# A change to a kernel

A Trainium2 kernel in raw Bass. Each change is traced through the code before it is run; then its result is given, and at the end why.

## The inputs

From the reference program:

~~~python
D_MODEL = 1024
BATCH = 1
SEQ = 256
DEPTH = 2
CHUNK = 64
N_MIXERS = 2
GLA_HEADS = 4
GLA_DK = D_MODEL // 2
GLA_DV = D_MODEL
GLA_DK_HEAD = GLA_DK // GLA_HEADS
GLA_DV_HEAD = GLA_DV // GLA_HEADS
GLA_GATE_RANK = 16
GLA_GATE_TAU = 16.0
GLA_IN_WIDTH = 2 * GLA_DK + 2 * GLA_DV + GLA_GATE_RANK
ATT_HEADS = 16
ATT_HEAD_DIM = D_MODEL // ATT_HEADS
LEFT_CHUNKS = 8
BAND = (LEFT_CHUNKS + 1) * CHUNK
MAX_REL = 128
N_REL = 2 * MAX_REL + 1
D_FF = 4 * D_MODEL
DEEPNORM_ALPHA = (2.0 * DEPTH) ** 0.25
DEEPNORM_BETA = (8.0 * DEPTH) ** -0.25
LN_EPS = 1e-5
RMS_EPS = 1e-6
NEG_INF = -1e30
N_GLA_LAYERS = (DEPTH + 1) // 2
N_ATT_LAYERS = DEPTH // 2
DEPTH_2 = 1
POOL_WIDTH = D_MODEL // 2
POOL_GROUPS = 4
POOL_GROUP_DIM = POOL_WIDTH // POOL_GROUPS
POOL_WINDOWS = (2, 4, 8, 16)
N_HEADS = 8
HEAD_DIM = 64
ATTN_WIDTH = N_HEADS * HEAD_DIM
ROT_DIM = HEAD_DIM // 4
ROPE_THETA = 500000.0
IDX_HEADS = 8
IDX_DIM = 64
TOPK_MAX = 256
Q_BLOCK = 128
N_BRANCH = 2
D_FF_2 = 2816
def setup_inputs(seed=0):
    out = dict(first_inputs(seed))
    for name, value in second_inputs(seed + 1).items():
        if name != "x":
            out[name + "_2"] = value
    return out
def setup_inputs(seed=0):
    import zlib
    import numpy as np
    out = dict(_drawn_inputs(seed))
    spreads = {}
    factors = {'gla_b_gk': 4.377,
     'gla_g_norm': 6.865,
     'att_b_in': 4.776,
     'att_rel_bias': 4.151,
     'conv_b_2': 4.264}
    for name, (base, spread) in spreads.items():
        noise = np.random.default_rng([zlib.crc32(name.encode()), seed]).standard_normal(out[name].shape)
        drawn = base * np.exp(spread * noise) if base else spread * noise
        out[name] = __import__('jax').numpy.asarray(drawn.astype(out[name].dtype))
    for name, factor in factors.items():
        out[name] = (out[name] * factor).astype(out[name].dtype)
    return out
~~~

## The kernel

This version passes the check below. Parts that the changes do not touch are left out, as marked.

~~~python
from contextlib import ExitStack
import numpy as np
import concourse.bass as bass
from concourse import mybir
F32 = mybir.dt.float32
F32R = mybir.dt.float32r
I32 = mybir.dt.int32
ACT = mybir.ActivationFunctionType
ALU = mybir.AluOpType
AX = mybir.AxisListType
P = 128
D = 1024
KT = D // P
S = 256
# ... lines 15 to 25 left out
TAKEN = -3e38
POOL_WINDOWS = (2, 4, 8, 16)
ATT2_H = 8
IDX_H = 8
# ... lines 30 to 33 left out
FT2 = D_FF2 // P
CW = 2048
N_RAW, N_SPLIT, N_ADA_RING = 3, 3, 4
ADA_COLS = 6 * D
ADA_CHUNKS = KT * ADA_COLS // CW
HALF = 512
U_BUSY = 4
LINE, STAYING, MOVING = 256, 128, 64
ASIDE = 40
INDEX_W = 2 * HD + IDX_H
def chunk_sizes():
    full, out = CW, []
    out += [KT * P] + [full] * 16
    out += [full] * (2 * (D_FF // 256))
# ... lines 48 to 64 left out
W = {name: i for i, name in enumerate(USES)}
# ... lines 66 to 68 left out
VEC_PARTS = [("c", KT), ("b_ada", DEPTH * 48), ("ln_g", 4 * KT), ("ln_b", 4 * KT), ("b_gk", 4),
             ("g_norm", 8), ("att_b", 24), ("pool_scale", 4), ("norm_mix", 8), ("norm_ffn", 8),
             ("conv_b", 2 * FT2), ("conv_w", 3 * 2 * FT2), ("norm_final", 8)]
VEC = {}
_at = 0
for _name, _n in VEC_PARTS:
    VEC[_name] = _at
# ... lines 76 to 82 stand in the diff
        self.sem, self.n = sem, 0
    def of(self, ins):
        ins.then_inc(self.sem, 1)
        self.n += 1
        return self.n
def build(nc, weights, ada, vecs, x_in, x_rows, ln_rows, final_row, w_gk2, rel_bias, pool_w, rope, pool_count, out):
    with ExitStack() as ctx:
        def sb(name, shape, dt=F32):
            return ctx.enter_context(nc.sbuf_tensor(name, shape, dt))
        def sem(name):
            return ctx.enter_context(nc.semaphore(name))
# ... lines 94 to 104 left out
        ada_raw = [sb(f"ada_raw{i}", [P, CW]) for i in range(N_ADA_RING)]
        c_row = sb("c_row", [P, D])
# ... lines 107 to 111 left out
        act_hi = sb("act_hi", [P, KT, S], F32R)
        act_lo = sb("act_lo", [P, KT, S], F32R)
        vec = sb("vec", [P, N_VEC])
        mods.append(sb("mods1", [P, 48]))
        norm_scale = sb("norm_scale", [P, 2, KT])
# ... lines 117 to 145 left out
        ps = ctx.enter_context(nc.psum_tensor("ps", [P, 8, 512], F32))
        work = [ps[:, b, :] for b in range(2)]
        y_acc = ps[:, 2:6, :].rearrange("p a (b n) -> p (a b) n", b=2)
        def v_of(name, n=0):
            return vec[:, VEC[name] + n:VEC[name] + n + 1]
        def mod(layer, which, n=None):
            if n is None:
                return mods[layer][:, which * KT:(which + 1) * KT]
            return mods[layer][:, which * KT + n:which * KT + n + 1]
        def bank(w):
            return work[w % 2]
# ... lines 157 to 160 left out
        def turned_tile(at, t, k):
            if at in BY_HALF:
                return ps[:, TURN_BANKS[at][2 * t + k // 4], k % 4 * P:(k % 4 + 1) * P]
            return ps[:, TURN_BANKS[at][k // 2], k % 2 * S + t * P:k % 2 * S + (t + 1) * P]
        def turned_pair(at, k):
            return ps[:, TURN_BANKS[at][k // 2], k % 2 * S:(k % 2 + 1) * S]
# ... lines 167 to 267 left out
        MLPS = ((D_FF // 256, 2, J_MLP0, "up0_", 0), (D_FF // 256, 2, J_MLP1, "up1_", 16), (FT2, 1, J_CONV, "cv", 32))
        def up_chunk(m, i):
            n = MLPS[m][0]
            return MLPS[m][2] + (2 * n - 4 if i == n - 1 else max(2 * i - 1, 0))
        def up_use(m, i):
            return W[f"{MLPS[m][3]}{i}"]
# ... lines 274 to 277 left out
        u_summed, u_mods, q1_in, mods_in = (sem(n) for n in ("u_summed", "u_mods", "q1_in", "mods_in"))
# ... lines 279 to 287 left out
        lo_full = [sem(f"lo_full{i}") for i in range(N_SPLIT)]
        chunk_done = sem("chunk_done")
        bank_free = [sem(f"bank_free{i}") for i in range(2)]
        ada_used, gates_in, gates_out = sem("ada_used"), sem("gates_in"), sem("gates_out")
        consts_in, gla_consts_in, zeros_in = sem("consts_in"), sem("gla_consts_in"), sem("zeros_in")
        act_step, dve_step, pool_step = sem("act_step"), sem("dve_step"), sem("pool_step")
        scale_in, hi_in, cast_in, lo_in, x_in_place = (sem(n) for n in ("scale_in", "hi_in", "cast_in", "lo_in", "x_in_place"))
        c_exp, c_done, c_summed, c_row_in, y_bank, normed, act_normed, shift_in, x_turned, v_done, ss_in, var_in, row_pow, full_in = (
# ... lines 296 to 327 left out
        ROOT_AT, SHIFT_AT = (0, 2, 4, 6, 10, 12), (0, 2, 4)
        def y_ready(at, t, n):
            if t == n == 1:
                return chunk_done, TAILS[at][1] + 1
# ... lines 332 to 337 stand in the diff
            return act_normed, 3 * at + (3 if t else n + 1)
        def sync_program(e):
            e.dma_start(vec[:, :], vecs).then_inc(vec_in, 16)
            e.dma_start(dev[:, :, :], x_in).then_inc(x_arrived, 16)
            e.dma_start(g_w2[:, :], w_gk2).then_inc(w2_in, 16)
            for j, size in enumerate(SIZES):
                if j < N_RAW:
                    if j:
                        e.wait_ge(ada_used, 1 + j)
                else:
                    if j == N_RAW:
                        e.wait_ge(ada_used, KT - 1)
                    e.wait_ge(lo_full[j % N_SPLIT], (j - N_RAW) // N_SPLIT + 1)
                e.dma_start(weight_raw[j % N_RAW][:, 0:size], weights[j, :, 0:size]).then_inc(raw_full[j % N_RAW], 16)
                if j == J_GLA + 5:
# ... lines 353 to 358 left out
        def tensor_program(e):
            def mm(o, a, b, start=False):
                return e.matmul(o, a, b, start=start, stop=False, skip_group_check=True)
# ... lines 362 to 364 left out
                def at(n, k):
                    c = slice(n * P, (n + 1) * P)
                    start = fresh and k == 0 and outs[n][1] not in [b for _, b in outs[:n]]
                    if token_major:
                        a, al, b, bl = m_hi[:, k, c], m_lo[:, k, c], wh[:, k, :], wl[:, k, :]
                        return outs[n][0], (a, b), (al, b), (a, bl), start
                    a, al, b, bl = wh[:, k, c], wl[:, k, c], m_hi[:, k, :], m_lo[:, k, :]
                    return outs[n][0], (a, b), (a, bl), (al, b), start
                return at
            def chunk(j, outs, m_hi, m_lo, nk=KT, wide=256, ready=None):
                at = products(j, outs, m_hi, m_lo, nk, wide, True, False)
                e.wait_ge(hi_full[j % N_SPLIT], j // N_SPLIT + 1)
                for n in range(len(outs)):
                    for k in range(nk):
                        o, one, two, _, start = at(n, k)
                        if ready and n == 0:
                            e.wait_ge(*ready(k))
                        mm(o, *one, start=start)
                        mm(o, *two)
                e.wait_ge(lo_full[j % N_SPLIT], j // N_SPLIT + 1)
                for n in range(len(outs)):
                    for k in range(nk):
# ... lines 387 to 406 stand in the diff
                ts, c = slice(t * P, (t + 1) * P), slice(n * HALF, (n + 1) * HALF)
                for k in range(nk):
                    b = w[:, k, c]
                    if lo and j in MOVED and k == nk - 1 and n == 1:
                        b = weight_lo[j % N_SPLIT][:, nk * D - HALF + ASIDE:nk * D + ASIDE]
                    last = mm(y_of(at, t, n), m_hi[:, k0 + k, ts], b, start=fresh and not lo and k == 0)
                    if not lo:
                        mm(y_of(at, t, n), m_lo[:, k0 + k, ts], w[:, k, c])
                return last
            def row_half(j, at, t, m_hi, m_lo, k0, nk, fresh):
                e.wait_ge(hi_full[j % N_SPLIT], j // N_SPLIT + 1)
                for n in range(2):
                    rows_of(j, at, t, n, m_hi, m_lo, k0, nk, fresh, False)
                e.wait_ge(lo_full[j % N_SPLIT], j // N_SPLIT + 1)
# ... lines 421 to 480 left out
            def v_half(j, t, w, ready=None, turn_at=None):
                ts = slice(t * P, (t + 1) * P)
                e.wait_ge(*emptied(w))
                for c in range(2):
# ... lines 485 to 487 left out
                    e.wait_ge(hi_full[(j + c) % N_SPLIT], (j + c) // N_SPLIT + 1)
                    for k in range(4):
                        if ready:
                            e.wait_ge(*ready(4 * c + k))
                        mm(bank(w), act_hi[:, 4 * c + k, ts], wh[:, k, :], start=(c == k == 0))
                        mm(bank(w), act_lo[:, 4 * c + k, ts], wh[:, k, :])
                    e.wait_ge(lo_full[(j + c) % N_SPLIT], (j + c) // N_SPLIT + 1)
                    for k in range(4):
                        last = mm(bank(w), act_hi[:, 4 * c + k, ts], wl[:, k, :])
                    if t:
                        last.then_inc(chunk_done, 1)
                if t == 0:
                    last.then_inc(v_done, 1)
            def keep_busy(use, n):
                e.wait_ge(*emptied(W[use]))
                for _ in range(n):
                    e.matmul(bank(W[use])[:, 0:P], ones_sq[:, :], ident[:, :], start=True, stop=True, skip_group_check=True)
            def mixer_values(j):
# ... lines 506 to 517 stand in the diff
                    for k in range(4):
                        last = mm(bank(W[f"mv{t}"]), act_hi[:, 4 * c + k, ts], ws[c][1][:, k, :])
                    return last
                e.wait_ge(*emptied(W["mv0"]))
# ... lines 522 to 533 stand in the diff
                return [(bank(w)[:, i * S:(i + 1) * S], w % 2) for i in range(n)]
            def y_tiles(first, n):
                return [(y_acc[:, first + i, :], 2 + (first + i) // 2) for i in range(n)]
            def project(j, w):
                e.wait_ge(*emptied(w))
                chunk(j, work_tiles(w), act_hi, act_lo)
            def first_mods(f):
                slot = f % N_ADA_RING
                raw = ada_raw[slot][:, 0:D].rearrange("p (k n) -> p k n", k=KT)
                e.wait_ge(ada_full[slot], 16 * (f // N_ADA_RING + 1))
                if f >= 2:
                    e.wait_ge(u_mods, f - 1)
                for k in range(KT):
                    last = mm(ps[:, 6 + f % 2, 0:P], raw[:, k, :], c_act[:, k:k + 1].broadcast_to([P, P]), start=(k == 0))
                last.then_inc(u_summed, 1)
            def first_chunk(j, outs, wide, tiles):
# ... lines 550 to 552 left out
                for k in tiles:
                    e.wait_ge(lo_in, LO_U + k + 1)
                    for n in range(len(outs)):
                        o, one, two, three, start = at(n, k)
# ... lines 557 to 566 left out
            for _ in range(U_BUSY):
                e.matmul(ps[:, 5, 0:P], ones_sq[:, :], ident[:, :], start=True, stop=True, skip_group_check=True)
            first = ((0, work_tiles(W["gk"], 1), P), (1, work_tiles(W["q0"]), 256),
                     (2, [(q1_ps[:, n, :], 4) for n in range(2)], 256))
            for f in range(4):
                first_mods(f)
            first_mods(4)
            first_chunk(*first[0], range(3))
            first_mods(5)
            first_chunk(*first[0], (3,))
            first_chunk(*first[1], range(2))
            first_mods(6)
            first_chunk(*first[0], (4,))
            first_chunk(*first[1], range(2, 5))
            first_mods(7)
            first_chunk(*first[0], (5,))
            first_chunk(*first[1], (5,))
            first_chunk(*first[2], range(6))
            for c in first:
                first_chunk(*c, (6, 7)).then_inc(chunk_done, 1)
            e.wait_ge(*evacuated(W["gk"]))
            e.wait_ge(w2_in, 16)
# ... lines 589 to 680 left out
            out0_half(0, 1).then_inc(chunk_done, 1)
# ... lines 682 to 685 left out
            out0_half(1, 1).then_inc(chunk_done, 1)
            gla_turn(3)
            tail(0, [((lo_in, LO_GLA + 2 * h + 2), gla_hi, gla_lo, 2 * h) for h in (2, 3)], 2)
            e.wait_ge(lo_in, LO_GLA + KT)
            turn(0, 0)
            keep_busy("up0_0", 10)
            turn(0, 1)
            keep_busy("up0_0", 5)
            def up_down(m, at):
                n_blocks, tiles, _, _, h0 = MLPS[m]
                def down(i):
# ... lines 697 to 703 stand in the diff
                    project(up_chunk(m, i), up_use(m, i))
                project(up_chunk(m, n_blocks - 1), up_use(m, n_blocks - 1))
                down(n_blocks - 3)
                if m == 2:
                    last_tail([((hid_lo_in, h0 + i + 1), hid_hi[m][i % 2], hid_lo[m][i % 2])
                               for i in (n_blocks - 2, n_blocks - 1)])
                else:
                    tail(at + 1, [((hid_lo_in, h0 + i + 1), hid_hi[m][i % 2], hid_lo[m][i % 2], 0)
                                  for i in (n_blocks - 2, n_blocks - 1)], tiles)
# ... lines 713 to 901 left out
            for h in range(2):
# ... lines 903 to 906 left out
                chunk(J_MERGE + 2 * h, y_tiles(0, 4), m_mix_hi, m_mix_lo, nk=4, wide=512,
                      ready=(lambda k: (mix_lo_in, k + 1)) if h == 0 else None)
# ... lines 909 to 912 left out
                chunk(J_MERGE + 2 * h + 1, y_tiles(4, 4), m_o_hi, m_o_lo, nk=4, wide=512,
                      ready=(lambda k: (att_out, k + 1)) if h == 0 else None)
# ... lines 915 to 925 left out
        def scalar_program(e):
            own = Steps(act_step)
            def split_hi(j):
                r, h, size = j % N_RAW, j % N_SPLIT, SIZES[j]
                e.wait_ge(raw_full[r], 16 * (j // N_RAW + 1))
                if j >= N_SPLIT:
                    e.wait_ge(chunk_done, j - N_SPLIT + 1)
                e.activation(weight_hi[h][:, 0:size], weight_raw[r][:, 0:size], ACT.Copy).then_inc(hi_full[h], 1)
            def evacuate(j, w, dst, src, scale=1.0):
                e.wait_ge(chunk_done, j + 1)
                e.activation(dst, src, ACT.Copy, scale=scale).then_inc(bank_free[w % 2], 1)
            def modulation(at, k):
                if at < 3:
                    return norm_scale[:, 0, k:k + 1], norm_scale[:, 1, k:k + 1], ACT.Identity
                return v_of("norm_mix" if at == 3 else "norm_ffn", k), 0.0, ACT.Copy
            def input_hi(at):
                for k in range(KT):
                    if k % 4 == 0:
                        e.wait_ge(x_turned, 4 * at + 3 + k // 4)
                    scale, bias, func = modulation(at, k)
                    if k % 4 < 2:
                        e.activation(act_hi[:, k, :], turned_pair(at, k), func, bias=bias, scale=scale).then_inc(hi_in, 1)
                        e.activation(square[:, k, :], turned_pair(at, k), func, bias=bias, scale=scale).then_inc(hi_in, 1)
# ... lines 949 to 954 stand in the diff
                for k in range(4):
                    src = turned_tile(at, t, k)
                    scale, bias, func = modulation(at, k)
                    e.activation(act_hi[:, k, ts], src, func, bias=bias, scale=scale).then_inc(hi_in, 1)
                    if t:
                        e.wait_ge(lo_in, LO_AT[at] + k + 1)
                    e.activation(full[:, k, :], src, func, bias=bias, scale=scale).then_inc(hi_in, 1)
                for k in range(4, KT):
                    e.wait_ge(full_in, FULL_AT[at] + 4 * t + k - 3)
                    e.activation(act_hi[:, k, ts], full[:, k, :], ACT.Copy).then_inc(hi_in, 1)
            def norm_rows(at, t, n):
                z = dev_rows[:, t, n * HALF:(n + 1) * HALF]
                e.wait_ge(shift_in, SHIFT_AT[at] + t + 1)
                e.activation(z, z, ACT.Identity, bias=row_root[:, t, 2:3],
                             scale=row_root[:, t, 1:2]).then_inc(act_normed, 1)
# ... lines 970 to 978 left out
            for k in range(KT):
                scale, bias = norm_scale[:, 0, k:k + 1], mod(0, 0, k)
# ... lines 981 to 1120 left out
            def att_exp1(h):
                for a, cols in ((0, slice(0, P)), (1, slice(P, 3 * P))):
                    x = 2 * h + a
                    e.wait_ge(s_max, x + 1)
                    e.activation(at_s[h % 2][:, cols], at_s[h % 2][:, cols], ACT.Exp, bias=at_stat[:, 0, x:x + 1],
                                 accum_out=at_stat[:, 1, x:x + 1]).then_inc(s_exp, 1)
            def att_exp(n, h, s, st):
                e.wait_ge(s_max, 2 * n + 1)
                e.activation(s[h % 2][:, 0:P], s[h % 2][:, 0:P], ACT.Exp, bias=st[h % 2][:, 0:1],
                             accum_out=st[h % 2][:, 2:3]).then_inc(s_exp, 1)
                e.wait_ge(s_max, 2 * n + 2)
                e.activation(s[h % 2][:, P:3 * P], s[h % 2][:, P:3 * P], ACT.Exp, bias=st[h % 2][:, 1:2],
                             accum_out=st[h % 2][:, 3:4]).then_inc(s_exp, 1)
# ... lines 1134 to 1139 left out
            def att_out_hi(n):
                e.wait_ge(o_turned, n + 1)
                e.activation(at_hi[:, n, :], ps[:, 6 + n % 2, S:2 * S], ACT.Identity,
                             bias=v_of("att_b", 16 + n)).then_inc(cast_in, 1)
# ... lines 1144 to 1171 left out
            input_hi(2)
            mlp(1)
            def row_squares(at, t, n):
                e.wait_ge(x_added, 4 * (at - 3) + 2 * t + n + 1)
                e.activation(junk[:, 2 * t + n, :], res[:, t, n * HALF:(n + 1) * HALF], ACT.Square,
                             scale=D ** -0.5, accum_out=square_sum[:, t, n:n + 1]).then_inc(ss_in, 1)
            split_hi(HELD[3])
            for n in range(2):
# ... lines 1180 to 1190 stand in the diff
            split_hi(J_MIX + 4)
            e.wait_ge(chunk_done, J_MIX + 3)
            e.activation(m_ik[:, :], bank(W["idx"])[:, 0:S], ACT.Copy).then_inc(ik_in, 1)
            e.activation(m_iw_rows[0:IDX_H, :], bank(W["idx"])[0:IDX_H, S:2 * S], ACT.Copy,
                         scale=IDX_H ** -0.5).then_inc(bank_free[W["idx"] % 2], 1)
# ... lines 1196 to 1203 left out
            def index_relu(h):
# ... lines 1205 to 1207 left out
                e.activation(relu_tmp[h % 2], ps[:, 2 + h % 4, 0:3 * P], ACT.Relu, scale=HD ** -0.5).then_inc(idx_relu, 1)
# ... lines 1209 to 1224 left out
            for h in range(ATT2_H):
# ... lines 1226 to 1229 left out
                if h in (4, 5):
                    e.wait_ge(pool_mm, h - 3)
                    e.wait_ge(roped, 21)
                    for g in (2 * (h - 4), 2 * (h - 4) + 1):
                        e.activation(m_mix_hi[:, g, :], bank(W[f"pool{h - 4}"])[:, g % 2 * S:(g % 2 + 1) * S], ACT.Copy,
                                     scale=v_of("pool_scale", g)).then_inc(mix_hi_in, 1)
# ... lines 1236 to 1246 left out
            for h in range(2):
                split_hi(J_MERGE + 2 * h + 2)
                split_hi(J_MERGE + 2 * h + 3)
                for i in range(2):
                    c = slice(4 * h + 2 * i, 4 * h + 2 * i + 2)
                    e.wait_ge(merge_sum, 2 * h + i + 1)
                    e.wait_ge(chunk_done, J_MERGE)
                    e.activation(act_hi[:, c, :], dev[:, c, :], ACT.Copy).then_inc(merge_cast, 1)
            for i in range(3):
                split_hi(J_OUT2 + 2 + i)
            for n in range(2):
                row_squares(4, 0, n)
            row_squares(4, 1, 0)
            for n in range(2):
# ... lines 1261 to 1267 stand in the diff
                e.wait_ge(chunk_done, up_chunk(2, i) + 1)
                if i >= 2:
                    e.wait_ge(hid_lo_in, 32 + i - 1)
                for x in range(2):
                    col = FT2 * x + i
                    e.activation(cv[p][:, x, :], halves(w)[:, x, :], ACT.Identity, bias=v_of("conv_b", col),
                                 scale=v_of("conv_w", 2 * 2 * FT2 + col)).then_inc(conv_in, 1)
                if mid is not None:
# ... lines 1276 to 1279 left out
                if i >= 2:
                    e.wait_ge(chunk_done, down_chunk(2, i - 2) + 1)
# ... lines 1282 to 1298 left out
        def vector_program(e):
            own = Steps(dve_step)
            def split_lo(j, part=0, parts=1):
# ... lines 1302 to 1310 left out
                ins = e.tensor_tensor(weight_lo[h][:, a + at:b + at], weight_raw[r][:, c], weight_hi[h][:, c].bitcast(F32),
# ... lines 1312 to 1315 left out
            def ada_chunk():
                n = ada_at[0]
                ada_at[0] += 1
                (layer, which), q, slot = MODS[(n - KT) // 4], (n - KT) % 4, n % N_ADA_RING
                e.wait_ge(ada_full[slot], 16 * (n // N_ADA_RING + 1))
                e.wait_ge(c_row_in, 1)
                for x in range(2):
                    raw, col = ada_raw[slot][:, x * D:(x + 1) * D], KT * which + 2 * q + x
                    ins = e.scalar_tensor_tensor(out=raw, in0=raw, scalar=1.0, in1=c_row[:, :], op0=ALU.mult, op1=ALU.mult,
                                                 accum_out=mods[layer][:, col:col + 1])
                ins.then_inc(ada_used, 1)
            def add_bias(layer, which, kinds=1):
                w, b = kinds * KT, VEC["b_ada"] + 48 * layer + KT * which
                m = mods[layer][:, KT * which:KT * which + w]
                e.wait_ge(ada_used, mods_end(layer, which + kinds - 1))
                e.tensor_tensor(m, m, vec[:, b:b + w], ALU.add).then_inc(mods_in, 1)
            def gate_columns(at):
# ... lines 1333 to 1335 left out
                e.wait_ge(ada_used, mods_end(layer, which))
                e.scalar_tensor_tensor(out=m, in0=m, scalar=1.0, in1=vec[:, b:b + KT], op0=ALU.add,
                                       op1=ALU.add).then_inc(gates_in, 1)
            def first_input():
                def feature_sums(f):
                    slot = f % N_ADA_RING
                    e.wait_ge(ada_full[slot], 16 * (f // N_ADA_RING + 1))
                    raw = ada_raw[slot][:, D:2 * D]
                    e.scalar_tensor_tensor(out=raw, in0=raw, scalar=1.0, in1=c_row[:, :], op0=ALU.mult, op1=ALU.mult,
                                           accum_out=mod(0, 1, f)).then_inc(ada_used, 1)
                def mods_of_tile(f):
                    b = VEC["b_ada"] + f
                    e.wait_ge(ada_used, f + 1)
                    e.scalar_tensor_tensor(out=norm_scale[:, 0, f:f + 1], in0=mod(0, 1, f), scalar=1.0,
                                           in1=vec[:, b + KT:b + KT + 1], op0=ALU.add, op1=ALU.add).then_inc(u_scale, 1)
                    e.wait_ge(u_summed, f + 1)
                    e.tensor_tensor(mod(0, 0, f), ps[:, 6 + f % 2, 0:1], vec[:, b:b + 1], ALU.add).then_inc(u_mods, 1)
                def residue(f):
                    e.wait_ge(hi_in, 2 * f + 2)
                    e.tensor_tensor(act_lo[:, f, :], square[:, f, :], act_hi[:, f, :].bitcast(F32),
                                    ALU.subtract).then_inc(lo_in, 1)
                e.wait_ge(c_row_in, 1)
                for f in range(KT):
                    feature_sums(f)
                    if f:
                        residue(f - 1)
                    mods_of_tile(f)
                    if f in (2, 4, 6):
# ... lines 1364 to 1374 stand in the diff
                        e.wait_ge(hi_in, HI_AT[at] + k // 4 * 6 + 2 * (k % 4) + 2)
                    else:
                        e.wait_ge(hi_in, HI_AT[at] + k // 4 * 6 + k % 4 + 3)
                        e.wait_ge(full_in, FULL_AT[at] + k // 4 * 2 + k % 4 - 1)
                    e.tensor_tensor(act_lo[:, k, :], square[:, k, :], act_hi[:, k, :].bitcast(F32),
                                    ALU.subtract).then_inc(lo_in, 1)
                if at < 3:
                    e.wait_ge(scale_in, at + 1)
                for a in (0, 4):
                    if a and between:
                        between()
                    e.wait_ge(x_turned, 4 * at + 3 + a // 4)
                    for k in (a + 2, a + 3):
                        full_value(at, k, square[:, k, :], turned_pair(at, k))
                    for k in range(a, a + 4):
                        residue(k)
            def input_lo_half(at, t, between=None):
                ts = slice(t * P, (t + 1) * P)
                if t == 0 and at < 3:
                    e.wait_ge(scale_in, at + 1)
                def residue(k):
                    e.wait_ge(hi_in, HI_AT[at] + 12 * t + (2 * k + 2 if k < 4 else k + 5))
                    if k >= 4:
                        e.wait_ge(full_in, FULL_AT[at] + 4 * t + k - 3)
                    e.tensor_tensor(act_lo[:, k, ts], full[:, k, :], act_hi[:, k, ts].bitcast(F32),
                                    ALU.subtract).then_inc(lo_in, 1)
                for k in range(4):
                    residue(k)
                    if k == 0:
                        e.wait_ge(x_turned, 4 * at + 2 * t + 2)
                    if t:
                        e.wait_ge(hi_in, HI_AT[at] + k + 9)
                        e.wait_ge(lo_in, LO_AT[at] + k + 5)
                    full_value(at, k + 4, full[:, k + 4, :], turned_tile(at, t, k + 4))
                if between:
                    between()
                for k in range(4, KT):
                    residue(k)
# ... lines 1413 to 1422 left out
            def ln_part(at, t, n, between=None):
# ... lines 1424 to 1427 left out
                ins = e.tensor_tensor(z, y_of(at, t, n), gate_row(at)[:, n * HALF:(n + 1) * HALF], ALU.mult)
# ... lines 1429 to 1473 left out
            def residual(idx):
# ... lines 1475 to 1479 left out
                for t in range(ST):
                    e.wait_ge(dve_step, i[t])
                    e.scalar_tensor_tensor(out=res[:, t, :], in0=row_b[:, :], scalar=ALPHA, in1=res[:, t, :], op0=ALU.mult,
                                           op1=ALU.add).then_inc(x_in_place, 1)
            def square_root(at, t):
                e.wait_ge(ss_in, 4 * (at - 3) + 2 * t + 2)
                e.tensor_scalar(row_root[:, t, 2:3], square_sum[:, t, 0:1], square_sum[:, t, 1:2], RMS_EPS, ALU.add,
                                ALU.add).then_inc(var_in, 1)
# ... lines 1488 to 1491 left out
            def add_part(at, t, n):
                c = slice(n * HALF, (n + 1) * HALF)
                e.wait_ge(*y_ready(at, t, n))
                e.tensor_tensor(res[:, t, c], y_of(at, t, n), res[:, t, c], ALU.add).then_inc(x_added, 1)
            e.wait_ge(c_exp, 1)
            n = own.of(e.tensor_scalar(c_act[:, :], c_act[:, :], 1.0, None, ALU.add))
            e.wait_ge(dve_step, n)
            n = own.of(e.reciprocal(c_act[:, :], c_act[:, :]))
            e.wait_ge(dve_step, n)
            e.tensor_tensor(c_act[:, :], c_act[:, :], vec[:, VEC["c"]:VEC["c"] + KT], ALU.mult).then_inc(c_done, 1)
            ada_at[0] = KT
            first_input()
            split_lo(3)
            ada_chunk()
            e.wait_ge(gate_done, 1)
            for h in range(GLA_H):
                e.tensor_scalar(g_la[:, h * S:(h + 1) * S], gate_ps[:, h, :], v_of("b_gk", h), None,
                                ALU.add).then_inc(gate_read, 1)
            ada_chunk()
            split_lo(4)
            e.wait_ge(gate_read, GLA_H)
            e.wait_ge(log_gate, 1)
            n = own.of(e.scalar_tensor_tensor(out=g_en[:, :], in0=g_la[:, :], scalar=0.0, in1=g_e[:, :], op0=ALU.min,
                                              op1=ALU.subtract))
            e.wait_ge(dve_step, n)
            e.wait_ge(gla_consts_in, 10)
            e.tensor_tensor_scan(out=g_la[:, :], data0=g_scan, data1=g_en[:, :], initial=0.0, op0=ALU.mult,
                                 op1=ALU.add).then_inc(cum_in, 1)
            cum4 = g_la[:, :].rearrange("p (c t) -> p c t", t=CHUNK)
            e.wait_ge(cum_in, 1)
            e.tensor_tensor(g_qn[:, :, :].rearrange("p h (c t) -> p (h c) t", t=CHUNK),
                            cum4[:, :, CHUNK - 1:CHUNK].broadcast_to([P, GLA_H * NCH, CHUNK]), cum4,
                            ALU.subtract).then_inc(end_in, 1)
# ... lines 1525 to 1762 left out
            input_lo(2)
            split_lo(HELD[2])
            mlp(1)
            ln_variance(0, [ln_part(3, 0, n) for n in range(2)])
# ... lines 1767 to 1777 stand in the diff
                a, b = rope_tmp[0][:, 0:m, :], rope_tmp[1][:, 0:m, :]
                cb, sb_ = (v.unsqueeze(1).broadcast_to([P, m, S]) for v in (cos_t, sin_t))
                e.wait_ge(*at)
                e.wait_ge(tables_in[0], 16)
# ... lines 1782 to 1785 left out
                e.tensor_tensor(b, ps[:, 7, 0:m * S].rearrange("p (a t) -> p a t", a=m), sb_, ALU.mult).then_inc(roped, 1)
                e.wait_ge(roped, 3 * n + 2)
                e.tensor_tensor(x, a, b, ALU.add).then_inc(roped, 1)
            def index_sum(h):
                e.wait_ge(idx_relu, h + 1)
                e.wait_ge(iw_in, 1)
                for a, cols in ((0, slice(0, P)), (1, slice(P, 3 * P))):
                    rel, w = relu_tmp[h % 2][:, cols], m_iw[:, a, h:h + 1]
                    if h == 0:
                        ins = e.tensor_scalar(m_score[:, cols], rel, w, None, ALU.mult)
                    else:
                        e.wait_ge(idx_sum, 2 * (h - 1) + a + 1)
                        ins = e.scalar_tensor_tensor(out=m_score[:, cols], in0=rel, scalar=w, in1=m_score[:, cols],
# ... lines 1799 to 1801 left out
            def top(n):
                for i in range(top_at[0], top_at[0] + n):
# ... lines 1804 to 1808 left out
                    if i // 2 % 2 == 0:
                        ins = e.max(m_top[:, a, :], m_score[:, cols])
                    else:
                        ins = e.match_replace(m_score[:, cols], m_top[:, a, :], m_score[:, cols], TAKEN)
# ... lines 1813 to 1858 left out
            def pool_residue(half):
                for i in range(2):
# ... lines 1861 to 1865 left out
                    ins = e.tensor_scalar(pool_scaled, bank(W[f"pool{half}"])[:, i * S:(i + 1) * S], v_of("pool_scale", g), None,
# ... lines 1867 to 1894 left out
            for h in range(2):
# ... lines 1896 to 1906 left out
                for i, c in enumerate(cs):
                    e.wait_ge(att_gated, 2 * h + i + 1)
                    e.tensor_tensor(dev[:, c, :], dev[:, c, :], square[:, c, :], ALU.add).then_inc(merge_sum, 1)
                for i, c in enumerate(cs):
                    e.wait_ge(merge_cast, 2 * h + i + 1)
                    e.wait_ge(merge_sum, 2 * h + i + 1)
                    e.tensor_tensor(act_lo[:, c, :], dev[:, c, :], act_hi[:, c, :].bitcast(F32),
                                    ALU.subtract).then_inc(merged, 1)
# ... lines 1915 to 1918 left out
                add_part(4, 0, n)
            add_part(4, 1, 0)
            square_root(4, 0)
# ... lines 1922 to 1928 stand in the diff
                b = halves(w)
                def tap(n, x):
                    return v_of("conv_w", 2 * FT2 * n + FT2 * x + i)
                if half_lo is not None:
                    split_lo(half_lo, 0, 2)
                e.wait_ge(conv_in, 2 * i + 2)
                steps = [own.of(e.scalar_tensor_tensor(
                    out=cv[p][:, x, 1:S], in0=b[:, x, 0:S - 1], scalar=tap(1, x), in1=cv[p][:, x, 1:S], op0=ALU.mult,
                    op1=ALU.add)) for x in range(2)]
                e.wait_ge(dve_step, steps[0])
                e.scalar_tensor_tensor(out=cv[p][:, 0, 2:S], in0=b[:, 0, 0:S - 2], scalar=tap(0, 0),
                                       in1=cv[p][:, 0, 2:S], op0=ALU.mult, op1=ALU.add).then_inc(conv_tap, 1)
                e.wait_ge(dve_step, steps[1])
                e.scalar_tensor_tensor(out=cv[p][:, 1, 2:S], in0=b[:, 1, 0:S - 2], scalar=tap(0, 1),
                                       in1=cv[p][:, 1, 2:S], op0=ALU.mult, op1=ALU.add).then_inc(bank_free[w % 2], 1)
# ... lines 1944 to 1986 left out
        def gpsimd_program(e):
            own = Steps(pool_step)
            loaded = [0]
            def load_ada(n=1):
                for i in range(loaded[0], min(loaded[0] + n, DEPTH * ADA_CHUNKS)):
                    if i >= N_ADA_RING:
                        e.wait_ge(ada_used, i - N_ADA_RING + 1)
                        if i < KT + N_ADA_RING:
                            e.wait_ge(u_summed, i - N_ADA_RING + 1)
                    if i == KT:
                        e.wait_ge(ada_full[(KT - 1) % N_ADA_RING], 16 * ((KT - 1) // N_ADA_RING + 1))
                    e.dma_start(ada_raw[i % N_ADA_RING][:, :], ada[i]).then_inc(ada_full[i % N_ADA_RING], 16)
                    loaded[0] = i + 1
            def head_power(h):
                e.wait_ge(o_squared, 2 * h + 2)
                n = own.of(e.tensor_tensor(head_sum[:, h, :], head_sum[:, h, :], rms_eps[:, :], ALU.add))
# ... lines 2003 to 2145 left out
        def _(e):
# ... lines 2147 to 2149 left out
def _weights(a):
# ... lines 2151 to 2193 left out
    out = np.zeros((len(parts), P, CW), np.float32)
    for j, x in enumerate(parts):
        assert x.shape[1] == SIZES[j], (j, x.shape, SIZES[j])
        out[j, :, :x.shape[1]] = x
    return out
def _ada(w):
    t = w.reshape(DEPTH, KT, P, 6, D)
    shift, scale = t[0, :, :, 0].reshape(KT, P, KT, P), t[0, :, :, 1].reshape(D, KT, P)
    shift = shift.transpose(2, 1, 0, 3).reshape(KT, P, D)
    out = [np.concatenate([shift, scale.transpose(1, 2, 0)], 2)]
    for layer, which in MODS:
        x = t[layer, :, :, which]
        if (layer, which) in GATE_MODS:
            x = x.reshape(D, P, KT).transpose(2, 1, 0)
        else:
            x = x.reshape(D, KT, P).transpose(1, 2, 0)
        out.append(x.reshape(4, 2, P, D).transpose(0, 2, 1, 3).reshape(4, P, CW))
    return np.ascontiguousarray(np.concatenate(out))
def _cols(v):
    return np.ascontiguousarray(v).reshape(-1, P).T
# ... lines 2214 to 2230 left out
def kernel(**inputs):
# ... lines 2232 to 2235 left out
    vec = np.concatenate([
# ... lines 2237 to 2266 left out
~~~

## The check

Each version is built for the chip and then run in the instruction-level simulator with its race detector on. The run must end, and the outputs must be finite and agree with the reference within bounds. A version can fail by a data race, a semaphore race, a deadlock, NaN or inf, wrong values, a read of memory that it has not written, or a refusal by the build. The simulator fills memory that was never written with NaN and refuses most reads of bytes that still belong to an earlier tile. The race detector takes semaphore waits and drains, with what follows from them, as order. Queue order serves between TensorE's matmuls and transposes, except in the row-tile case below; on another engine it does not order a compute instruction's write after an earlier compute instruction's read, whatever the distance. It also counts as data races, when nothing orders them, two engines on one PSUM bank and 32-partition quadrant, reads included; two matmuls from different row tiles of one tiling mode into one bank and quadrant; and two Pool instructions in which different Q7 cores both read or both write the same 16 partitions, the cores being counted from each operand's start partition. A wait on an engine's compute instruction covers its earlier compute instructions. Most reads of SBUF or PSUM bytes last written under another tensor's name are refused, padding included.

## Change 1, to the kernel above

~~~diff
--- before.py
+++ after.py
@@ -76,7 +76,8 @@
     _at += _n
 N_VEC = _at
 LO_U, LO_GLA, LO_LN0, LO_LN1, LO_ATT, LO_LN2, LO_MIX, LO_FFN = 0, 8, 16, 24, 40, 48, 56, 72
-LO_AT, HI_AT, FULL_AT = (LO_LN0, LO_LN1, LO_LN2, LO_MIX, LO_FFN), (16, 28, 52, 64, 88), (0, 4, 12, 16, 24)
+LO_AT, HI_AT, FULL_AT = (LO_LN0, LO_LN1, LO_LN2, LO_MIX, LO_FFN), (16, 28, 52, 64, 80), (0, 4, 12)
+MIX_FIRST = 6
 HELD = (J_MLP0 + 1, J_ATT + 1, J_MLP1 + 1, J_MIX + 1, J_CONV + 1)
 class Steps:
     def __init__(self, sem):
@@ -332,6 +333,10 @@
             return y_bank, 3 * at + 2 * t + n + 1
         def x_ready(at, t=0):
             return lambda k: (lo_in, LO_AT[at] + KT * t + k + 1)
+        def hi_ready(at, t=0):
+            if at >= 3:
+                return lambda k: (hi_in, HI_AT[at] + KT * t + k + 1)
+            return lambda k: (hi_in, HI_AT[at] + k // 4 * 6 + (2 * (k % 4) + 1 if k % 4 < 2 else k % 4 + 3))
         def rows_normed(at, t, n):
             if t == 1 and n == 0:
                 return normed, at + 1
@@ -387,20 +392,22 @@
                         o, _, _, three, _ = at(n, k)
                         last = mm(o, *three)
                 last.then_inc(chunk_done, 1)
-            def chunk_by_k(j, w, ready):
+            def chunk_by_k(j, w, hi, lo):
                 e.wait_ge(*emptied(w))
                 at = products(j, work_tiles(w), act_hi, act_lo, KT, 256, True, False)
                 e.wait_ge(hi_full[j % N_SPLIT], j // N_SPLIT + 1)
+                e.wait_ge(lo_full[j % N_SPLIT], j // N_SPLIT + 1)
                 for k in range(KT):
-                    e.wait_ge(*ready(k))
+                    e.wait_ge(*hi(k))
                     for n in range(2):
-                        o, one, two, _, start = at(n, k)
+                        o, one, _, three, start = at(n, k)
                         mm(o, *one, start=start)
-                        mm(o, *two)
-                e.wait_ge(lo_full[j % N_SPLIT], j // N_SPLIT + 1)
-                for n in range(2):
-                    for k in range(KT):
-                        last = mm(at(n, k)[0], *at(n, k)[3])
+                        mm(o, *three)
+                for k in range(KT):
+                    e.wait_ge(*lo(k))
+                    for n in range(2):
+                        o, _, two, _, _ = at(n, k)
+                        last = mm(o, *two)
                 last.then_inc(chunk_done, 1)
             def rows_of(j, at, t, n, m_hi, m_lo, k0, nk, fresh, lo):
                 w = (weight_lo if lo else weight_hi)[j % N_SPLIT][:, 0:nk * D].rearrange("p (k n) -> p k n", k=nk)
@@ -506,12 +513,17 @@
                 ws = [[x[(j + c) % N_SPLIT][:, 0:CW].rearrange("p (k n) -> p k n", k=4) for x in (weight_hi, weight_lo)]
                       for c in range(2)]
                 def high(t, c):
-                    ts, ready = slice(t * P, (t + 1) * P), x_ready(3, t)
+                    ts = slice(t * P, (t + 1) * P)
                     e.wait_ge(hi_full[(j + c) % N_SPLIT], (j + c) // N_SPLIT + 1)
                     for k in range(4):
-                        e.wait_ge(*ready(4 * c + k))
+                        e.wait_ge(*hi_ready(3, t)(4 * c + k))
                         mm(bank(W[f"mv{t}"]), act_hi[:, 4 * c + k, ts], ws[c][0][:, k, :], start=(c == k == 0))
-                        mm(bank(W[f"mv{t}"]), act_lo[:, 4 * c + k, ts], ws[c][0][:, k, :])
+                def residues(t, tiles):
+                    ts = slice(t * P, (t + 1) * P)
+                    for k in tiles:
+                        e.wait_ge(*x_ready(3, t)(k))
+                        last = mm(bank(W[f"mv{t}"]), act_lo[:, k, ts], ws[k // 4][0][:, k % 4, :])
+                    return last
                 def low(t, c):
                     ts = slice(t * P, (t + 1) * P)
                     e.wait_ge(lo_full[(j + c) % N_SPLIT], (j + c) // N_SPLIT + 1)
@@ -522,12 +534,15 @@
                 high(0, 0)
                 low(0, 0)
                 high(0, 1)
-                keep_busy("mv1", 6)
+                residues(0, range(MIX_FIRST))
                 turn(3, 1)
-                keep_busy("mv1", 3)
+                residues(0, range(MIX_FIRST, KT))
+                keep_busy("mv1", 2)
                 high(1, 0)
-                low(1, 0).then_inc(chunk_done, 1)
+                low(1, 0)
                 high(1, 1)
+                residues(1, range(4)).then_inc(chunk_done, 1)
+                residues(1, range(4, KT))
                 low(0, 1).then_inc(v_done, 1)
                 low(1, 1).then_inc(chunk_done, 1)
             def work_tiles(w, n=2):
@@ -697,7 +712,7 @@
                     p = i % 2
                     e.wait_ge(hid_lo_in, h0 + i + 1)
                     row_chunk(down_chunk(m, i), at + 1, hid_hi[m][p], hid_lo[m][p], 0, tiles, i == 0)
-                chunk_by_k(up_chunk(m, 0), up_use(m, 0), x_ready(at))
+                chunk_by_k(up_chunk(m, 0), up_use(m, 0), hi_ready(at), x_ready(at))
                 project(up_chunk(m, 1), up_use(m, 1))
                 for i in range(2, n_blocks - 1):
                     down(i - 2)
@@ -949,6 +964,16 @@
                     else:
                         e.wait_ge(full_in, FULL_AT[at] + k // 4 * 2 + k % 4 - 1)
                         e.activation(act_hi[:, k, :], square[:, k, :], ACT.Copy).then_inc(hi_in, 1)
+            def root_mean_hi(at, t=None):
+                for k in range(KT):
+                    if t is None and k % 4 == 0:
+                        e.wait_ge(x_turned, 4 * at + 3 + k // 4)
+                    elif t is not None and k % 4 == 0:
+                        e.wait_ge(x_turned, 4 * at + 2 * t + 1 + k // 4)
+                    scale, bias, func = modulation(at, k)
+                    src = turned_pair(at, k) if t is None else turned_tile(at, t, k)
+                    dst = act_hi[:, k, :] if t is None else act_hi[:, k, t * P:(t + 1) * P]
+                    e.activation(dst, src, func, bias=bias, scale=scale).then_inc(hi_in, 1)
             def input_hi_half(at, t):
                 ts = slice(t * P, (t + 1) * P)
                 e.wait_ge(x_turned, 4 * at + 2 * t + 1)
@@ -1180,11 +1205,11 @@
                 row_squares(3, 0, n)
             for n in range(2):
                 scale_rows(3, 0, n)
-            input_hi_half(3, 0)
+            root_mean_hi(3, 0)
             for n in range(2):
                 row_squares(3, 1, n)
             scale_rows(3, 1, 1)
-            input_hi_half(3, 1)
+            root_mean_hi(3, 1)
             for t in range(ST):
                 split_hi(J_MIX + 2 + t)
                 v_out(J_MIX, W[f"mv{t}"], m_v[:, t, :], t)
@@ -1261,7 +1286,7 @@
                 scale_rows(4, 0, n)
             row_squares(4, 1, 1)
             scale_rows(4, 1, 1)
-            input_hi(4)
+            root_mean_hi(4)
             split_hi(HELD[4])
             def conv(i, mid=None):
                 w, p = W[f"cv{i}"], i % 2
@@ -1364,11 +1389,15 @@
                         split_lo(f // 2 - 1)
                 residue(KT - 1)
             def full_value(at, k, dst, src):
-                if at < 3:
-                    ins = e.tensor_scalar(dst, src, norm_scale[:, 0, k:k + 1], norm_scale[:, 1, k:k + 1], ALU.mult, ALU.add)
-                else:
-                    ins = e.tensor_scalar(dst, src, v_of("norm_mix" if at == 3 else "norm_ffn", k), None, ALU.mult)
-                ins.then_inc(full_in, 1)
+                e.tensor_scalar(dst, src, norm_scale[:, 0, k:k + 1], norm_scale[:, 1, k:k + 1], ALU.mult,
+                                ALU.add).then_inc(full_in, 1)
+            def root_mean_lo(at, tiles, t=None):
+                for k in tiles:
+                    e.wait_ge(*hi_ready(at, t or 0)(k))
+                    c = slice(0, S) if t is None else slice(t * P, (t + 1) * P)
+                    src = turned_pair(at, k) if t is None else turned_tile(at, t, k)
+                    e.scalar_tensor_tensor(out=act_lo[:, k, c], in0=src, scalar=v_of("norm_mix" if at == 3 else "norm_ffn", k),
+                                           in1=act_hi[:, k, c].bitcast(F32), op0=ALU.mult, op1=ALU.subtract).then_inc(lo_in, 1)
             def input_lo(at, between=None):
                 def residue(k):
                     if k % 4 < 2:
@@ -1767,11 +1796,13 @@
             last_rows(0, last_scaled(0))
             step = ln_part(3, 1, 0, lambda: square_root(3, 0))
             ln_variance(1, [step, ln_part(3, 1, 1)])
-            input_lo_half(3, 0)
             last_rows(1, last_scaled(1))
+            root_mean_lo(3, range(3), 0)
             square_root(3, 1)
+            root_mean_lo(3, range(3, MIX_FIRST), 0)
             rms_second(3)
-            input_lo_half(3, 1)
+            root_mean_lo(3, range(MIX_FIRST, KT), 0)
+            root_mean_lo(3, range(KT), 1)
             split_lo(HELD[3])
             def rope(n, x, at):
                 m = x.shape[1]
@@ -1922,7 +1953,7 @@
             add_part(4, 1, 1)
             square_root(4, 1)
             rms_second(4)
-            input_lo(4)
+            root_mean_lo(4, range(KT))
             split_lo(HELD[4])
             def conv(i, half_lo=None, whole_lo=None, wait_lo=None):
                 w, p = W[f"cv{i}"], i % 2
~~~

### Trace

1. The hunks, in order.
 - `HI_AT[4]` goes 88 to 80, `FULL_AT` loses its last two entries, and `MIX_FIRST = 6` is added.
 - `hi_ready` is new and gives a `hi_in` threshold per tile.
 - `chunk_by_k` takes `hi` and `lo`: hi×hi and hi×low-weight products first, act_lo products second. It waits for `lo_full` up front.
 - `mixer_values`: `high` drops its act_lo product, `residues` is new, `keep_busy` counts shrink, and the first `chunk_done` moves.
 - `up_down` passes `hi_ready(at), x_ready(at)`.
 - `root_mean_hi` is new on ScalarE: one activation per tile from the turn banks into `act_hi`.
 - ScalarE calls at 3 (t 0 and 1) and at 4 become `root_mean_hi`.
 - `full_value` keeps only the at<3 form. `root_mean_lo` is new on VectorE: PSUM tile × weight − `act_hi`, into `act_lo`.
 - VectorE calls at 3 are interleaved with `last_rows`, `square_root` and `rms_second`; the call at 4 is `root_mean_lo(4, range(KT))`.

2. Counts of `hi_in`. A half-wise input formerly gave 8 + 4 increments per half, 24 in all, so 64 became 88. `root_mean_hi(3, t)` now gives 8 per half, 16 in all: 64 + 16 = 80, the new `HI_AT[4]`. For at 3, t=1, k=7 the threshold is 64+8+7+1 = 80, the last increment. For at 4, k=0 it is 81 and k=7 is 88. `lo_in` stays at 8 per half at 3 (56 to 72) and 8 at 4. `FULL_AT` is indexed only for at 0..2 in the printed callers that remain. Counts agree.

3. `hi_ready` for at<3: within four tiles ScalarE's order is hi0, full0, hi1, full1, hi2, hi3. The formula gives 1, 3, 5, 6, then 7 for k=4. Those are exactly the act_hi writes for whole-width inputs. Correct for at 0 and 2; the values of `at` passed to `up_down` are left out.

4. `chunk_by_k`: does `start` still come first? `at(n, k)` marks start at k=0 for the first tile of the bank, and `mm(o, *one, start=start)` is issued before the rest. With `token_major` False, `three` is (al, b) or (a, bl) only as returned by `return outs[n][0], (a, b), (a, bl), (al, b), start`, where a is the high weight and bl is m_lo. So `two` uses act_lo and `three` uses the low weight with act_hi. The second loop waits `lo(k)` before `two`. All three products are formed once. Closed.

5. `mixer_values`: the first `chunk_done` releases weight slot j. Uses of ws[0]: high(0,0), low(0,0), residues(0, 0..3), high(1,0), low(1,0), residues(1, 0..3). The increment sits on the last of these. ws[1] is used until low(1,1), which carries the second. mv0's last product is low(0,1), with `v_done`. The count is unchanged, and matmuls complete in program order per the Trainium skill's TensorE page. Closed.

6. Does `residues(0, range(6))` before `turn(3, 1)` deadlock? VectorE makes tiles 0..2, then `square_root(3, 1)` waits `ss_in` ≥ 4, given by ScalarE's `row_squares(3, 1, 1)`, which follows `root_mean_hi(3, 0)`. That needs `turn(3, 0)`, already issued on TensorE. Those squares wait on `x_added`; the moved `last_rows(1, ...)` comes ahead of them on VectorE, though its body is left out. Tiles 3..5 follow, ahead of `rms_second(3)`. Then TensorE passes to the turn. No cycle in the printed lines.

7. New operands: `scalar_tensor_tensor` has one PSUM tensor, one SBUF tensor and an SBUF pointer scalar, so the one-PSUM-input rule holds; the output is SBUF. The activation reads PSUM with an SBUF scale, as `modulation(at, k)` already did. Legal.

8. Bank sharing in the new pair. `turned_pair(at, k)` is bank `TURN_BANKS[at][k // 2]`, so tiles 0 and 1 share a bank. `turned_tile` is `[2 * t + k // 4]` for a by-half input (four tiles in a bank) and `[k // 2]` otherwise. In every case tiles 0 and 1 share a bank, over all 128 partitions.
 - ScalarE at 4: tile 0 reads the bank, `.then_inc(hi_in, 1)` makes 81; tile 1 then reads the same bank, giving 82.
 - VectorE at 4: `e.wait_ge(*hi_ready(at, t or 0)(k))` with k=0 waits for 81, then reads `turned_pair(4, 0)`.
 Is VectorE's read of tile 0 ordered against ScalarE's read of tile 1? The wait at 81 covers ScalarE only through tile 0. ScalarE waits on nothing from VectorE between tiles; its only wait there is `x_turned` at k=0 and k=4. Neither order holds.

9. Could an earlier VectorE wait cover all of ScalarE's tiles at 4? VectorE's preceding printed lines are `square_root(4, 1)`, which waits `ss_in` from row squares issued before `root_mean_hi(4)`, and `rms_second(4)`, whose body is omitted. The turn of the second row half needs `scale_rows(4, 1, 1)`, which also precedes `root_mean_hi(4)`. No printed wait closes it. Pairs at k = 2, 4 and 6 are equally open.

10. At 3, t=0: the first three tiles run before `square_root(3, 1)`, so the `ss_in` ≥ 4 wait, which would cover all of `root_mean_hi(3, 0)`, comes too late for them. VectorE tile 0 waits for 65 while ScalarE's tile 1 (66) reads the same bank. Tiles 3..7 of t=0 are covered by that wait. At t=1 tile 0 waits for 73 and ScalarE tile 1 (74) is open again.

11. Contrast with the removed form: ScalarE read tiles 0..3 of a half (bank `TURN_BANKS[at][2 * t]`) and VectorE read tiles 4..7 (bank `TURN_BANKS[at][2 * t + 1]`), while the residue took `full` from SBUF. For pairs, ScalarE took k%4<2 and VectorE k%4≥2, in different banks. That division is gone, and nothing replaces it.

12. The Trainium skill's PSUM page states that ScalarE-read against VectorE-read on one bank and quadrant raises `PSUM_COLLISION`, and the check counts such reads as a data race. The values would otherwise match and no deadlock is in sight. The conflict is met first at 3, t=0 (tile 0 against tile 1), and recurs at t=1 and at 4. The forecast is a data race of the PSUM bank kind.

Verdict before the run: it fails with a data race (chance of passing: 5 in 100).

### Result

The version failed with a data race.

~~~text
PsumBankConflict: PSUM bank conflict (core 0): DVE READ(ps) and the earlier Activation READ(ps) both use PSUM bank 6, partitions 0-31, and nothing orders them: the earlier instruction is Activation instruction #336 and engine DVE is only synchronized with Activation instructions through #333.
Prior Instruction I-8640 : ACT Activation out=[dt.float32r@act_hi_set+768:[[2048, 128], [1, 128]]] in=[dt.float32@ps_set+3456:[[4096, 128], [1, 128]], 0, dt.float32@vec_set+211:[[408, 128], [1, 1]], 0] func=ActivationFunctionType.Copy  update:S[hi_in]++1
Current Instruction I-10674 : DVE TensorScalarPtr wait:S[hi_in]>=65 out=[dt.float32r@act_lo_set:[[2048, 128], [1, 128]]] in=[dt.float32@ps_set+3072:[[4096, 128], [1, 128]], dt.float32@vec_set+208:[[408, 128], [1, 1]], dt.float32@act_hi_set:[[2048, 128], [1, 128]]] op0=AluOpType.mult reverse0=False op1=AluOpType.subtract reverse1=False apply_transpose=False is_tensor_scalar_addr=False is_scalar_tensor_tensor=True is_tensor_tensor_scan=False negate_second_output=False  update:S[lo_in]++1
~~~

## Trying a fix

Steps 8 and 10 found this. The DVE instruction is tile 0 at 3: its wait is `hi_in` >= 65, ScalarE's #333. Activation #336 writes `act_hi_set+768` and reads `ps_set+3456`, tile 3 of the bank 6 that DVE reads at 3072. A repair can wait for the bank's last tile, also at 4.

~~~diff
--- before.py
+++ after.py
@@ -1394,5 +1394,5 @@
             def root_mean_lo(at, tiles, t=None):
                 for k in tiles:
-                    e.wait_ge(*hi_ready(at, t or 0)(k))
+                    e.wait_ge(*hi_ready(at, t or 0)(k | (1 if t is None else 3)))
                     c = slice(0, S) if t is None else slice(t * P, (t + 1) * P)
                     src = turned_pair(at, k) if t is None else turned_tile(at, t, k)
~~~

At 3 the waits become 68 and 72, then 76 and 80; at 4 they are 82, 84, 86 and 88. Each covers ScalarE's last read of the bank. ScalarE waits for no `lo_in` inside `root_mean_hi`, so no cycle appears and no count changes. The remaining risk is a second fault behind the first: the moved `last_rows`, the early `lo_full` wait, or a left-out reuse of a turn bank or of `full_in`. Chance of passing: 82 in 100.

The patched version passed the check.

The pass confirms that waiting for the last ScalarE read of each bank closes the conflict, and that none of the feared second faults shows; no chip ran the patched version. It is a cure. VectorE gives up its overlap with ScalarE inside one bank, while different banks can still overlap and `chunk_by_k` keeps its per-tile `hi_ready` waits. The new expression was run only as a whole, so no run shows by itself that t=1 or the input at 4 needed the later wait.

## Why change 1 failed

The rule that decides the case comes from the check and the PSUM page: one engine at a time on a bank and quadrant, read against read included. Before the change, the residue took `full` or `square` from SBUF, and the two engines' PSUM reads were split by bank. A chip would be harmed wherever the reads overlap: the page measures status 1004 and mostly wrong data for colliding reads.

The trace in hindsight. Steps 8 and 10 decided it. Step 10 paired tile 0 with tile 1 (66), which is equally unordered; the message names a later tile of the same bank. Recounted: 64 + 16 = 80, the thresholds 73 and 81, and the `ss_in` wait of 4*0 + 2 + 2 = 4.

Step 6 leaned on the left-out body of `last_rows`, and step 9 on that of `rms_second`. The patched version ran to its end with the same calls in the same order and only later thresholds in `root_mean_lo`. Earlier thresholds cannot block where later ones do not, so this settles the deadlock doubt of step 6 for the failing version too.

The conflicts that steps 9 and 10 expect at 4 and at t=1 were never shown by a message, since the first one stopped the check. The one patched line covers both.

To carry over. When a change makes a second engine access a PSUM bank and quadrant that another engine also uses, check that each access of the other engine there is ordered before it or after it, reads included. A wait for the tile it consumes orders only the accesses up to that tile.
